# A change to a kernel

A Trainium2 kernel in Tile. Each change is traced through the code before it is run; then its result is given, and at the end why.

## The inputs

From the reference program:

~~~python
D_MODEL = 1024
BATCH = 1
SEQ = 256
DEPTH = 2
HEAD_DIM = 64
N_Q_A = 16
N_KV_A = 2
GROUP_A = N_Q_A // N_KV_A
WINDOW = 128
BLOCK = 128
N_H_B = 16
ROT_DIM = HEAD_DIM // 4
ROPE_THETA = 500000.0
D_FF = -(-8 * D_MODEL // (3 * 256)) * 256
N_MIXERS = 2
N_A = (DEPTH + 1) // 2
N_B = DEPTH // 2
QKV_A = (N_Q_A + 2 * N_KV_A) * HEAD_DIM
QKV_B = 3 * N_H_B * HEAD_DIM
EPS = 1e-6
DEPTH_2 = 1
D_MIX = D_MODEL
D_A = D_MIX // 2
D_B = D_MIX - D_A
N_HEADS_A = 8
HEAD_DIM_A = D_A // N_HEADS_A
N_GROUPS_B = 8
GROUP_DIM_B = D_B // N_GROUPS_B
CHUNK = 128
CONV_WIDTH = 31
D_IN = 2 * D_A + 2 * D_B
D_FF_2 = -(-8 * D_MODEL // (3 * 256)) * 256
N_MOD = 6
_drawn_inputs = setup_inputs
def setup_inputs(seed=0):
    out = dict(first_inputs(seed))
    for name, value in second_inputs(seed + 1).items():
        if name != "x":
            out[name + "_2"] = value
    return out
def setup_inputs(seed=0):
    import zlib
    import numpy as np
    out = dict(_drawn_inputs(seed))
    spreads = {}
    factors = {'ada_b': 3.793,
     'norm1_g': 4.121,
     'q_norm_a': 8.0,
     'k_norm_a': 8.0,
     'sinks_a': 6.178,
     'b_in_2': 6.057,
     'a_ln_g_2': 18.811,
     'a_ln_b_2': 43.473,
     'b_conv_b_2': 4.953,
     'b_gn_g_2': 7.866,
     'b_gn_b_2': 40.211,
     'out_norm_a_g_2': 3.547,
     'out_norm_b_g_2': 2.994,
     'a_spatial_b_2': 4.201,
     'norm2_g_2': 4.137,
     'ada_f_b_2': 2.717}
    for name, (base, spread) in spreads.items():
        noise = np.random.default_rng([zlib.crc32(name.encode()), seed]).standard_normal(out[name].shape)
        drawn = base * np.exp(spread * noise) if base else spread * noise
        out[name] = __import__('jax').numpy.asarray(drawn.astype(out[name].dtype))
    for name, factor in factors.items():
        out[name] = (out[name] * factor).astype(out[name].dtype)
    return out
~~~

## The kernel

This version passes the check below. Parts that the changes do not touch are left out, as marked.

~~~python
from contextlib import ExitStack
import numpy as np
import concourse.bass as bass
import concourse.tile as tile
from concourse import mybir
from concourse._compat import with_exitstack
F32 = mybir.dt.float32
F32R = mybir.dt.float32r
I32 = mybir.dt.int32
AF = mybir.ActivationFunctionType
ALU = mybir.AluOpType
PSUM = bass.MemoryType.PSUM
AX = mybir.AxisListType
P = 128
S = 256
D = 1024
KT = D // P
# ... lines 18 to 23 left out
LNEXP = "natural_log_exp_and_others"
SILU = "silu_and_others"
GELU = "gelu_and_others"
W = ("w", "wo", "wq")
SIGM = "sigmoid_and_others"
C_ID, C_ROPE, C_COL = 0, 128, 256
# ... lines 30 to 44 left out
def block_kernel(ctx: ExitStack, tc: tile.TileContext, T: dict, out: bass.AP):
# ... lines 46 to 48 left out
    const = ctx.enter_context(tc.tile_pool(name="const", bufs=1))
    raw_p = ctx.enter_context(tc.tile_pool(name="raw", bufs=NRAW))
    hl_p = ctx.enter_context(tc.tile_pool(name="hl", bufs=NHL))
    acc_p = ctx.enter_context(tc.tile_pool(name="accs", bufs=2))
    res = ctx.enter_context(tc.tile_pool(name="res", bufs=1))
    tmp = ctx.enter_context(tc.tile_pool(name="tmp", bufs=2))
    ps_p = ctx.enter_context(tc.tile_pool(name="ps", bufs=1, space=PSUM))
    cyc = {"tags": [0, 1, 2, 3], "used": [0, 0, 0, 0], "i": 0}
    held, adds, turns = [], [], []
# ... lines 58 to 66 left out
    def ps(name, tag=None, hold=False):
        if tag is None:
            tag = min((i for i in cyc["tags"] if i not in held), key=lambda i: cyc["used"][i])
        if any(e[0] == tag for e in adds):
            flush_adds()
        cyc["i"] += 1
        cyc["used"][tag] = cyc["i"]
        cyc["tag"] = tag
        if hold:
            held.append(tag)
        return ps_p.tile([P, 512], F32, tag=f"ps{tag}", name=name)
    def accs(name):
        return [ps_p.tile([P, 2, 256], F32, tag=f"acc{b}", name=f"{name}{b}") for b in range(4)]
    items = []
    state = {"dma": 0, "prep": 0, "half": 0}
    ready = []
    def issue_dma():
# ... lines 84 to 88 left out
        t = raw_p.tile([P, 2048], F32, tag="raw", name=f"raw{j}")
        v = t[:, :it["a"] * it["b"]].rearrange("p (a b) -> p a b", a=it["a"])
        if it["kind"] == "wo":
            for h, s in enumerate(it["src"]):
                sp.dma_start(v[64 * h:64 * h + 64], s)
        elif it["kind"] == "adaS":
            for g in range(2):
                sp.dma_start(t.rearrange("p (k g f) -> p k g f", k=8, g=2)[:, :, g], it["src"][:, :, g])
        else:
            sp.dma_start(v, it["src"])
        it["t"] = t
    def half(name):
        return (hl_p.tile([P, 1024], F32R, tag="hi", name="hi" + name),
                hl_p.tile([P, 1024], F32R, tag="lo", name="lo" + name))
    def split_w(hi, lo, src, later=None):
        act.activation(hi, src, AF.Copy)
        low = lambda: dve.tensor_tensor(lo, src, hi.bitcast(F32), op=ALU.subtract)
        low() if later is None else later.append(low)
    def prep_one(later=None, kinds=("adaS", "ada") + W):
        j = state["prep"]
        while j < state["dma"] and (items[j].get("done") or items[j]["kind"] not in kinds):
# ... lines 110 to 116 left out
        if kind == "wq":
            hi, lo = half(f"q{j}")
            for a in range(2):
                src = t[:, a * 512:(a + 1) * 512].rearrange("p (t d) -> p t d", d=64)
                oh, ol = (x.rearrange("p (t a d) -> p t a d", a=2, d=64)[:, :, a, :] for x in (hi, lo))
                split_w(oh, ol, src, later)
            hi2, lo2 = half(f"k{j}")
            split_w(hi2[:, :256], lo2[:, :256], t[:, D:1280], later)
            ready.append((hi, lo))
            ready.append((hi2, lo2))
        elif kind in W:
            h = state["half"]
            hi, lo = half(f"{j}_{h}")
            split_w(hi, lo, t[:, h * 1024:(h + 1) * 1024], later)
            ready.append(tuple(x.rearrange("p (a b) -> p a b", a=it["a"] // 2) for x in (hi, lo)))
# ... lines 132 to 138 left out
    def finish(it, later=None):
        it["done"] = True
        while state["prep"] < len(items) and items[state["prep"]].get("done"):
            state["prep"] += 1
            issue_dma() if later is None else later.append(issue_dma)
    def prep(n=3):
        n = min(n, NHL - len(ready))
        while n > 0:
            k = prep_one()
            if k is None:
                return
            n -= k in W
    def get():
        tick()
        while len(ready) < 2:
            if prep_one() is None:
                assert prep_one(kinds=("adap",)) is not None
        return ready.pop(0), ready.pop(0)
# ... lines 157 to 161 left out
    def wk(w, k, per, cols):
        hi, lo = w[k // per]
        return hi[:, k % per, cols], lo[:, k % per, cols]
    fillers = []
    def fill(n):
        for _ in range(min(n, len(fillers))):
            fillers.pop(0)()
# ... lines 169 to 171 left out
    invf, eps, halfpi, eps64 = (cst[:, C_COL + i:C_COL + i + 1] for i in range(4))
# ... lines 173 to 181 left out
    colC = const.tile([P, P], F32, name="colC")
# ... lines 183 to 187 left out
    C0, C1, C2, C3, C4, C5, C6, C7 = 0, 16, 32, 36, 40, 44, 48, 52
    cond = const.tile([P, 16], F32, name="cond")
    bias_of = {"f0": colC[:, C0:C0 + 8], "f1": colC[:, C0 + 8:C0 + 16]}
# ... lines 191 to 194 left out
    groups, mods, open_groups, gtag = {}, {}, [], {}
    ones32 = const.tile([P, 32], F32, name="ones32")
    sel2 = const.tile([P, 2], F32, name="sel2")
    def mod(key):
        while key not in mods:
            if adds or turns:
                tick()
            elif fillers:
                fill(1)
            elif prep_one() is None:
                assert prep_one(kinds=("adap",)) is not None
        return mods[key]
    def columns(key, rows4):
        m = const.tile([P, 8], F32, name=f"mod_{key}")
        row = tmp.tile([P, 256], F32, tag="h32", name="adarow", bufs=4)
        act.activation(row, rows4[:, :256], AF.Copy)
        def turn():
            r = ps(f"cols_{key}")
            for h in range(2):
                pe.transpose(r[:, h * P:(h + 1) * P], row[:, h * P:(h + 1) * P], ident)
            def add():
                dve.tensor_tensor(m.rearrange("p (q h) -> p h q", h=2),
                                  r[:, :256].rearrange("p (h x) -> p h x", h=2)[:, :, 0:P:32],
                                  bias_of[key].rearrange("p (q h) -> p h q", h=2), op=ALU.add)
                mods[key] = m
            adds.append((cyc["tag"], add))
        turns.append([2, turn])
    def ada_item(key, src, col0, j, c0, kind):
        on_pe = kind == "adap"
        def run(t):
            if j == 0:
                if key in ("02", "03"):
                    groups[key] = ps_p.tile([P, 512], F32, tag="acc0", name=f"accp_{key}")
                elif on_pe:
                    groups[key] = ps(f"accp_{key}", hold=True)
                else:
                    while len(open_groups) > 1:
                        fill(1)
                    open_groups.append(key)
                    groups[key] = acc_p.tile([P, 1024], F32, tag="acc", name=f"acc_{key}")
            g = groups[key]
            for k in range(2):
                i = c0 + 2 * j + k
                tk = t[:, k * 1024:(k + 1) * 1024]
                if on_pe:
                    for q in range(4):
                        pe.matmul(g[32 * q:32 * q + 32, :256], cond[:, i:i + 1].to_broadcast([P, 32]), tk[:, q * 256:(q + 1) * 256],
                                  start=(j == 0 and k == 0), stop=(j == 3 and k == 1), skip_group_check=True)
                elif j == 0 and k == 0:
                    dve.tensor_scalar(g, tk, cond[:, i:i + 1], None, op0=ALU.mult)
                else:
# ... lines 246 to 251 stand in the diff
                def reduce():
                    r = ps(f"red_{key}")
                    for q in range(4):
                        pe.matmul(r[32 * q:32 * q + 32, :256], ones32, g[:, q * 256:(q + 1) * 256], skip_group_check=True)
                    open_groups.remove(key)
                    columns(key, r)
                fillers.append(reduce)
            if j == 0 and on_pe and key not in ("02", "03"):
                gtag[key] = cyc["tag"]
        return dict(kind=kind, a=2, b=1024, run=run,
                    src=src[j * 256:(j + 1) * 256, col0:col0 + 1024].rearrange("(k p) n -> p k n", p=P))
    ada_w, wqkv = T["ada_w"], T["wqkv_a"][0]
    hh = [None] * KT
    def new_h(kt):
        hi = res.tile([P, 256], F32R, tag=f"hh{kt}", name=f"hh{kt}")
        lo = res.tile([P, 256], F32R, tag=f"hl{kt}", name=f"hl{kt}")
        return hi, lo
    opair = {}
    def new_o(t):
        if t % 2 == 0:
            for n in "hl":
                opair[n] = res.tile([P, 2, 256], F32R, tag=f"o{n}{t // 2}", name=f"o{n}{t // 2}")
        return opair["h"][:, t % 2], opair["l"][:, t % 2]
    def h_stage1(kt, A, r):
        t = tmp.tile([P, 256], F32, tag="h32", name="h32", bufs=4)
        dve.scalar_tensor_tensor(t, xk(kt), A, r, op0=ALU.mult, op1=ALU.mult)
        return t
    def h_stage2(kt, t, B):
        hi, lo = new_h(kt)
        act.activation(hi, t, AF.Identity, bias=B)
        dve.scalar_tensor_tensor(lo, t, B, hi.bitcast(F32), op0=ALU.add, op1=ALU.subtract)
        hh[kt] = (hi, lo)
    start_r = {}
    def adaS_run(kt):
        def run(t):
# ... lines 287 to 294 left out
            act.activation(row, pr[:, :P], AF.Copy)
            def finish():
                pm = ps(f"adaSp{kt}")
                pe.matmul(pm[:, 0:2], row, sel2)
                m = tmp.tile([P, 3], F32, tag="adaSm", name=f"adaSm{kt}")
                dve.tensor_tensor(m[:, 0:2], pm[:, 0:2], colA[:, A2 + kt:A2 + kt + 9:8], op=ALU.add)
                dve.scalar_tensor_tensor(m[:, 2:3], m[:, 1:2], 1.0, colA[:, A3 + kt:A3 + kt + 1],
                                         op0=ALU.add, op1=ALU.mult)
# ... lines 303 to 306 left out
    def adaS_item(kt):
        return dict(kind="adaS", a=8, b=256, run=adaS_run(kt),
                    src=ada_w[0].rearrange("(k p) (g f) -> p k g f", p=P, f=D)[:, :, 0:2, kt * P:(kt + 1) * P])
    def wq_item(kt):
        return dict(kind="wq", a=1, b=1280, src=wqkv[kt * P:(kt + 1) * P, :].rearrange("p (a b) -> p a b", a=1))
    items += [adaS_item(0), wq_item(0), adaS_item(1)]
    for kt in range(1, KT):
        items.append(wq_item(kt))
        if kt + 1 < KT:
            items.append(adaS_item(kt + 1))
    def kp(w, c0, kind="w"):
        return dict(kind=kind, a=8, b=256, src=w[:, c0:c0 + 256].rearrange("(k p) n -> p k n", p=P))
    def rp(w, r):
        return dict(kind="w", a=2, b=1024, src=w[r * 256:(r + 1) * 256, :].rearrange("(k p) n -> p k n", p=P))
    seq = []
    wo = T["wo_a"][0]
    for j in range(4):
        seq.append(dict(kind="wo", a=2, b=1024,
                        src=[wo[o + j * P:o + (j + 1) * P, :].rearrange("(k p) n -> p k n", p=64) for o in (0, 512)]))
# ... lines 326 to 334 left out
    n_b1 = len(seq)
    for j in range(4):
        for part in range(3):
            seq.append(kp(T["wqkv_b"][0], part * D + j * 256, "w" if j + part else "wr"))
    for j in range(4):
        seq.append(rp(T["wo_b"][0], j))
    n_ffn1 = len(seq)
    ffn_seq(T["w_gate"][1], 0, T["w_up"][1], 0, T["w_down"][1])
# ... lines 343 to 349 stand in the diff
    ffn_seq(wfi, 0, wfi, FF, T["w_ffn_out_2"][0])
    n_end = len(seq)
    plan = []
    def place(keys, at, kind="ada"):
        for i, pos in enumerate(at):
            key = keys[i // 4]
            if key[0] == "f":
                src, g, c0 = T["ada_f_w_2"], int(key[1]), 8
            elif key[0] == "2":
                src, g, c0 = T["ada_w_2"][0], int(key[1]), 8
            else:
                src, g, c0 = ada_w[int(key[0])], int(key[1]), 0
            plan.append((pos, ada_item(key, src, g * D, i % 4, c0, kind)))
    def spread(keys, lo, hi, kind="ada"):
        n = 4 * len(keys)
        place(keys, [lo + (hi - lo) * (i + 0.5) / n for i in range(n)], kind)
# ... lines 366 to 372 stand in the diff
    pi = 0
    for n, s in enumerate(seq):
        while pi < len(plan) and plan[pi][0] <= n:
            items.append(plan[pi][1])
            pi += 1
        items.append(s)
# ... lines 379 to 383 left out
    def resid_bank(b, acc, g):
        for i in range(2):
            n = 2 * b + i
            dve.scalar_tensor_tensor(xT[b][:, i], acc[b][:, i], g[:, n:n + 1], xT[b][:, i],
                                     op0=ALU.mult, op1=ALU.add)
# ... lines 389 to 394 left out
        if b == 2:
            s2 = tmp.tile([P, 2, 256], F32, tag="sqs", name="sqs", bufs=1)
            dve.tensor_tensor(s2, nst[0], nst[1], op=ALU.add)
            nst["s"] = s2
        elif b == 3:
            dve.tensor_tensor(nst["s"], nst["s"], nst[2], op=ALU.add)
            nst["l"] = sq
        nst[b] = sq
    def rstd_of(pm, shape, tag):
        r = tmp.tile(shape, F32, tag=tag, name=tag)
        act.activation(r, pm, AF.Ln, bias=eps)
        act.activation(r, r, AF.Exp, scale=-0.5)
        return r
    def on_pe(n=1):
        tick()
        for _ in range(n):
            prep_one(kinds=("adap",))
    def mean_sq(f1=1, f2=2):
        pm = ps("msq")
        fill(f1)
        for i, (t, j) in enumerate(((nst["s"], 0), (nst["s"], 1), (nst["l"], 0), (nst["l"], 1))):
            pe.matmul(pm[:, :256], ones1k, t[:, j], start=(i == 0), stop=(i == 3))
        r = rstd_of(pm[:, :256], [P, 256], "rstd")
        fill(f2)
        return r
    def norm_h(r, A, B):
        ts_ = {}
        for kt in range(KT + 1):
            if kt < KT:
                ts_[kt] = h_stage1(kt, A[:, kt:kt + 1], r)
            if kt > 0:
                h_stage2(kt - 1, ts_[kt - 1], B[:, kt - 1:kt])
    def scale_cols(name, sc, gain):
# ... lines 428 to 436 stand in the diff
    def chunk_nat(o, w):
        for tb in range(2):
            t = slice(tb * P, tb * P + P)
            for k in range(KT):
                mm3(o[:, tb * 256:(tb + 1) * 256], hh[k][0][:, t], hh[k][1][:, t], wk(w, k, 4, slice(0, 256)),
                    k == 0, k == KT - 1)
    def chunk_down(acc, w, hs, first, last, tail):
        if not last:
            for k in range(2):
# ... lines 446 to 451 stand in the diff
                    for k in range(2):
                        mm3(acc[b][:, n % 2], *wk(w, k, 1, slice(n * P, (n + 1) * P)), hs[k], False, k == 1)
                tail(b)
    def advance(acc, hs, order, gkey, skey, ckey, name, gain, first=False):
        act.preload_act_table_set(LNEXP)
        g, B = mod(gkey), mod(skey)
        A = scale_cols(name, mod(ckey), gain)
        prep(2)
        w = get()
# ... lines 461 to 464 left out
        def scaled(b):
            for i in range(2):
                act.activation(ax[b][:, i, :256], xT[b][:, i], AF.Copy, scale=A[:, 2 * b + i:2 * b + i + 1])
        for b in order[:3]:
            new_ax(b)
        for j, b in enumerate(order):
            for n in (2 * b, 2 * b + 1):
                for k in range(2):
                    mm3(acc[b][:, n % 2], *wk(w, k, 1, slice(n * P, (n + 1) * P)), hs[k], first, k == 1)
            if j == 3:
                new_ax(b)
            for i in range(2):
                n = 2 * b + i
                dve.scalar_tensor_tensor(xT[b][:, i], acc[b][:, i], g[:, n:n + 1], xT[b][:, i],
                                         op0=ALU.mult, op1=ALU.add)
# ... lines 480 to 487 left out
            if j == 2:
                s2 = tmp.tile([P, 2, 256], F32, tag="sqs", name="sqs", bufs=1)
                dve.tensor_tensor(s2, sq[0], sq[1], op=ALU.add)
            elif j == 3:
                dve.tensor_tensor(s2, s2, sq[2], op=ALU.add)
        prep(2)
        it = next(x for x in items[state["prep"]:] if x["kind"] == "wr")
        wc = it["t"].rearrange("p (k n) -> p k n", k=KT)
        pp = [ps_p.tile([P, 512], F32, tag=f"acc{order[n]}", name=f"pa{n}") for n in range(2)]
        for b in order:
            for i in range(2):
                for n in range(2):
# ... lines 500 to 506 stand in the diff
                r = rstd_of(pm[:, :256], [P, 256], "rstd")
        finish(it)
        norm_h(r, A, B)
        fill(2)
        return pp, r
    def evac(p, r):
        t = tmp.tile([P, 256], F32, tag="h32", name="pr", bufs=4)
        dve.tensor_tensor(t, p[:, :256], r, op=ALU.mult)
# ... lines 515 to 517 left out
    def ffn(start, hooks={}):
        pend = None
        for i in range(NCH):
# ... lines 521 to 523 left out
            if i == 0:
                pp, r = start
                act.preload_act_table_set(SILU)
                for n in range(2):
                    t, c = evac(pp[n], r)
                    act.activation(sg[:, n * 256:(n + 1) * 256], t, AF.Silu, bias=c)
            else:
                w = get()
                pg = ps("pg")
                chunk_mm(pg, w, False)
                act.activation(sg, pg, AF.Silu)
            prep()
            w = get()
            pu = ps("pu")
            chunk_mm(pu, w, i == 0)
            m = res.tile([P, 2, 256], F32, tag=f"ol{2 + i % 2}", name="m")
            m2 = m.rearrange("p a b -> p (a b)")
            for n in range(2):
                s = slice(n * 256, n * 256 + 256)
                dve.tensor_tensor(m2[:, s], sg[:, s], pu[:, s], op=ALU.mult)
# ... lines 544 to 546 left out
            prep()
            if i == 1:
                acc = accs("ff")
            if pend is not None:
                chunk_down(acc, get(), pend, i == 1, False, None)
                prep()
            pend = [(mh[:, k], ml[:, k]) for k in range(2)]
        return acc, pend
    with tc.manual_schedule():
        xn0 = [acc_p.tile([P, 1024], F32, tag="acc", name=f"xn{j}") for j in range(2)]
        act.dma_start(stA[A0:A0 + 8, :], rows(T["c"][0]))
        act.dma_start(stA[A1:A1 + 8, :], rows(T["c_2"][0]))
        act.preload_act_table_set(SILU)
# ... lines 560 to 580 left out
        for c, n in ((C2, "b_conv_b_2"), (C3, "b_gn_g_2"), (C4, "b_gn_b_2"), (C5, "out_norm_a_g_2"), (C6, "out_norm_b_g_2")):
# ... lines 582 to 600 left out
        ssq = tmp.tile([P, 2], F32, tag="lv", name="ssq", bufs=1)
        junk = hl_p.tile([P, 1024], F32R, tag="hi", name="junk").bitcast(F32)
        px = accs("px")
        act.activation(junk, xn0[0], AF.Square, accum_out=ssq[:, 0:1])
        act.activation(cond, colA[:, 0:16], AF.Silu)
# ... lines 606 to 609 left out
        dve.tensor_scalar(ang, posf, invf, None, op0=ALU.mult)
        dve.tensor_scalar(posf, ang, 1.0 / TWO_PI, MAGIC, op0=ALU.mult, op1=ALU.add)
        dve.tensor_scalar(posf, posf, -MAGIC, None, op0=ALU.add)
# ... lines 613 to 615 left out
        for cc in (c1, c2, c3):
            dve.scalar_tensor_tensor(ang, posf, -cc, ang, op0=ALU.mult, op1=ALU.add)
# ... lines 618 to 622 left out
        act.activation(cosT, ang, AF.Sin, scale=-1.0, bias=halfpi)
        act.preload_act_table_set(LNEXP)
        for j in range(2):
            for kt in range(KT):
# ... lines 627 to 633 left out
        act.activation(ssq, ssq, AF.Ln, scale=1.0 / D, bias=eps)
        act.activation(ssq, ssq, AF.Exp, scale=-0.5)
        prep_one()
        pm = ps("rrow")
        for j in range(2):
            dg = tmp.tile([P, P], F32, tag="h32", name="rdiag", bufs=4)
            dve.tensor_scalar(dg, ident, ssq[:, j:j + 1], None, op0=ALU.mult)
            pe.matmul(pm[:, j * P:(j + 1) * P], ones1k, dg)
        start_r["r"] = tmp.tile([P, 256], F32, tag="rstd", name="rstd0")
        act.activation(start_r["r"], pm[:, :256], AF.Copy, scale=float(D))
# ... lines 644 to 651 left out
        cyc["tags"] = [0, 1, 2]
        for kt in range(KT):
            w = get()
            for n in range(2):
                mm3(kv[:, n * 256:(n + 1) * 256], *(x[:, n * P:(n + 1) * P] for x in w[1]), hh[kt],
                    kt == 0 and n == 0, kt == KT - 1)
            if kt + 1 < KT:
                start_r[kt + 1]()
                prep_one()
            for t in range(8):
                mm3(qacc[t // 2][:, t % 2], *(x[:, t * P:(t + 1) * P] for x in w[0]), hh[kt],
                    kt == 0 and t % 2 == 0, kt == KT - 1)
            if kt + 2 < KT:
                prep_one()
            if kt == 3:
                pt = ps("stCt")
                pe.transpose(pt[:, :54], stC[:54, :], ident[:54, :54])
                dve.tensor_copy(colC[:, :54], pt[:, :54])
            if kt == 5:
# ... lines 671 to 679 left out
                pool.tensor_scalar(cosG, cosT, colC[:, C7:C7 + 1], 0.0, op0=ALU.mult, op1=ALU.add)
                Pg = tmp.tile([P, P], F32, tag="rp2", name="Pg", bufs=1)
                pool.tensor_scalar(Pg, ropeP, colC[:, C7:C7 + 1], 0.0, op0=ALU.mult, op1=ALU.add)
# ... lines 683 to 688 left out
                pool.tensor_scalar(nsnk, snk2, -1.0, 0.0, op0=ALU.mult, op1=ALU.add)
# ... lines 690 to 696 left out
        qR = [tmp.tile([P, 2, 256], F32, tag=f"qR{b}", name=f"qR{b}", bufs=1) for b in range(4)]
        fac = tmp.tile([P, 8, 4], F32, tag="fac", name="fac", bufs=1)
        nfac = tmp.tile([P, 8, 4], F32, tag="nfac", name="nfac", bufs=1)
        def rope1(b):
            src = qacc[b].rearrange("p a b -> p (a b)")
# ... lines 702 to 706 left out
        def rope2(b, qs, sq):
            def bank(i):
                return ps_p.tile([P, 512], F32, tag=f"acc{i}", name="rope")
# ... lines 710 to 729 left out
        pm, pr = ps("kms"), ps("krot")
# ... lines 731 to 761 left out
        def stage_max(t, scs):
# ... lines 763 to 765 left out
            for a in range(2):
                sm = tmp.tile([P, 3 * P], F32, tag=("az", "spl")[a], name=f"sm{a}", bufs=3)
                for qb, s in QB:
                    c = 2 * qb + a
                    dve.tensor_tensor_reduce(sm[:, s], scs[a][:, s], mask[:, s], 1.0, NEG,
                                             op0=ALU.add, op1=ALU.max, accum_out=m4[:, c:c + 1])
                sms.append(sm)
            stat[t] = (m4, sms)
        def stage_bias(t):
            m4, sms = stat[t]
            nb = tmp.tile([P, 4], F32, tag="nb", name="nb")
            dve.tensor_tensor(nb, m4, nfac[:, t], op=ALU.mult)
            dve.tensor_tensor(nb, nb, nsnk[:, 4 * t:4 * t + 4], op=ALU.min)
            es = tmp.tile([P, 4], F32, tag="es", name="es")
            dve.tensor_tensor(es, nb, snk2[:, 4 * t:4 * t + 4], op=ALU.add)
            stat[t] = (nb, es, sms)
        def stage_exp(t):
            nb, es, sms = stat[t]
            l4 = tmp.tile([P, 4], F32, tag="l4", name="l4")
            act.activation(es, es, AF.Exp)
            for a in range(2):
                for qb, s in QB:
                    c = 2 * qb + a
                    act.activation(sms[a][:, s], sms[a][:, s], AF.Exp, scale=fac[:, t, c:c + 1], bias=nb[:, c:c + 1],
                                   accum_out=l4[:, c:c + 1])
            stat[t] = (l4, es, sms)
        def stage_scale(t):
            l4, es, sms = stat[t]
            l = tmp.tile([P, 4], F32, tag="lsum", name="lsum")
            dve.tensor_tensor(l, l4, es, op=ALU.add)
            rl = tmp.tile([P, 4], F32, tag="rl", name="rl")
            dve.reciprocal(rl, l)
            for a in range(2):
                for qb, s in QB:
                    c = 2 * qb + a
                    if SC[a]:
                        dve.tensor_scalar(sms[a][:, s], sms[a][:, s], rl[:, c:c + 1], None, op0=ALU.mult)
                    else:
                        act.activation(sms[a][:, s], sms[a][:, s], AF.Copy, scale=rl[:, c:c + 1])
        def stage_tr(t):
            _, _, sms = stat.pop(t)
            pts = []
            for a in range(2):
# ... lines 809 to 812 left out
                act.activation(ptb, pp[:, :3 * P], AF.Copy)
                pts.append(ptb)
            ptr_[t] = pts
        def stage_pv(t):
# ... lines 817 to 822 left out
            hi, lo = new_o(t)
            act.activation(hi, po[:, :256], AF.Copy)
            dve.tensor_tensor(lo, po[:, :256], hi.bitcast(F32), op=ALU.subtract)
            oA[t] = (hi, lo)
        yacc, wo_q = [], []
        def wo_chunk(j):
            box = {}
            def piece(k, n0):
                def f():
                    if not yacc:
                        yacc.extend(accs("ya"))
                    if not box:
                        box["w"] = get()
# ... lines 836 to 843 left out
        on_pe(2)
        scs = stage_scores(0)
        later = []
        order = ("a", "a", "w", "", "w", "", "w", "w", "", "")
        for t in range(10):
# ... lines 849 to 858 left out
            if t < 3:
                on_pe()
# ... lines 861 to 878 left out
            for what in order[t]:
                if what == "a":
                    on_pe()
# ... lines 882 to 895 left out
        act.activation(identr, ident, AF.Copy)
# ... lines 897 to 902 left out
        act.activation(smask, gen, AF.Copy)
# ... lines 904 to 908 left out
        act.activation(tri, gen[:, 0:2 * P], AF.Copy)
        ntri, nones = tri[:, 0:P], tri[:, P:2 * P]
        oB = [None] * 8
        def group_steps(g, qg, kg, vg, zalloc):
            st = {}
            def s1(h):
                def f():
                    zt = st["z", h] = zalloc(h)
                    sl = slice((h % 2) * 64, (h % 2) * 64 + 64)
                    q, k = qg[:, h // 2], kg[:, h // 2]
                    pe.matmul(zt[:, 0:256], k[sl, 0:P], q[sl, :], start=True, stop=False, skip_group_check=True)
                    pe.matmul(zt[:, 256:384], k[sl, P:256], q[sl, P:256], start=False, stop=False, skip_group_check=True)
                    pe.matmul(zt[:, 0:384], identr, smask, start=False, stop=False, skip_group_check=True)
                    az = tmp.tile([P, 384], F32, tag="az", name="az", bufs=3)
                    act.activation(az, zt[:, :384], AF.Abs)
                    act.activation(az, az, AF.Exp, scale=-1.0)
                    act.activation(az, az, AF.Ln, bias=1.0)
                    dve.scalar_tensor_tensor(az, zt[:, :384], 0.0, az, op0=ALU.max, op1=ALU.add)
                    sh = tmp.tile([P, 384], F32R, tag="spl", name="sph", bufs=3)
                    sl_ = tmp.tile([P, 384], F32R, tag="spll", name="spll", bufs=2)
                    split_w(sh, sl_, az)
                    st["sp", h] = (sh, sl_)
                return f
            def s2(h):
                def f():
                    zt = st["z", h]
                    for i, s in enumerate(st["sp", h]):
                        pe.matmul(zt[:, :384], ntri, s, start=False, stop=False, skip_group_check=True)
                        pe.matmul(zt[:, P:256], nones, s[:, 256:384], start=False, stop=(i == 1), skip_group_check=True)
                    am = tmp.tile([P, 384], F32, tag="am", name="am", bufs=3)
                    act.activation(am, zt[:, :384], AF.Exp)
                    st["am", h] = am
                return f
            def s3(h):
                def f():
                    if h % 2 == 0:
                        st["po"] = ps("pob")
                    po, am = st["po"], st["am", h]
                    sl = slice((h % 2) * 64, (h % 2) * 64 + 64)
                    cs = slice(h * 64, h * 64 + 64)
                    pe.matmul(po[sl, :256], vg[:, 0, cs], am[:, 0:256], start=True, stop=False, skip_group_check=True)
                    pe.matmul(po[sl, P:256], vg[:, 1, cs], am[:, 256:384], start=False, stop=True, skip_group_check=True)
                    if h % 2 == 1:
                        t = 2 * g + h // 2
                        hi, lo = new_o(t)
                        act.activation(hi, po[:, :256], AF.Copy)
# ... lines 955 to 961 stand in the diff
        def run_steps(n):
# ... lines 963 to 968 stand in the diff
                    t, c = evac(start[0][n], start[1])
                    act.activation(qg[:, n], t, AF.Identity, bias=c)
                    act.activation(qg[:, n], qg[:, n], AF.Copy, scale=0.125)
            else:
                w = get()
# ... lines 974 to 992 stand in the diff
            vg = tmp.tile([P, 2, 256], F32, tag="vg", name="vg")
            act.activation(vg.rearrange("p a b -> p (a b)"), pvv, AF.Copy)
# ... lines 995 to 1009 stand in the diff
            pool.memset(ypad[i][:, 0:30], 0.0)
        wsT = res.tile([P, 8, P], F32, tag="wsT", name="wsT")
        bsT = tmp.tile([P, 4, P], F32, tag="vg", name="bsT")
        brow = [tmp.tile([P, 512], F32, tag="kg" if i < 2 else "vg", name=f"brow{i}") for i in range(3)]
        wsn = []
        def spatial_load():
            wsn[:] = [tmp.tile([P, 4, P], F32, tag=f"qR{i}", name=f"wsn{i}", bufs=1) for i in range(2)]
# ... lines 1017 to 1020 left out
            pool.dma_start(brow[0], T["b_in_2"][0, 512:1024].partition_broadcast(P))
            pool.dma_start(brow[1], T["a_ln_g_2"][0].partition_broadcast(P))
            pool.dma_start(brow[2], T["a_ln_b_2"][0].partition_broadcast(P))
        def spatial_turn():
            for h2 in range(2):
# ... lines 1026 to 1028 left out
                act.activation(wsT[:, 4 * h2:4 * h2 + 4].rearrange("p a b -> p (a b)"), pw, AF.Copy)
# ... lines 1030 to 1033 left out
        act.preload_act_table_set(SIGM)
        conv_q = []
        yc = [tmp.tile([P, 2, 256], F32, tag=f"yc{i}", name=f"yc{i}", bufs=1) for i in range(2)]
        def ycv(i):
            return yc[i // 2][:, i % 2]
        def taps(n):
            for _ in range(min(n, len(conv_q))):
                i, j = conv_q.pop(0)
                w = colD[:, 4 * j + i:4 * j + i + 1]
                src = ypad[i][:, j:j + S]
                if j == 0:
# ... lines 1045 to 1061 stand in the diff
        for j in range(2):
            if j == 0:
                vals = []
                for n in range(2):
                    t, c = evac(start[0][n], start[1])
                    dve.tensor_tensor(c, c, binc(8 + n), op=ALU.add)
                    vals.append((t, c))
            else:
                w = get()
                pval = ps("pval")
# ... lines 1072 to 1078 stand in the diff
            sgt = tmp.tile([P, 512], F32, tag="sg", name="sgt")
            for n in range(2):
                i = 2 * j + n
# ... lines 1082 to 1113 stand in the diff
            pe.matmul(pm, bd64, y2)
            dve.tensor_tensor(y2, y2, pm, op=ALU.subtract)
            sq = tmp.tile([P, 512], F32, tag="qg", name="gsq")
            act.activation(sq, y2, AF.Square)
            return sq
        def gn2(j, sq):
            y2 = yc[j].rearrange("p a b -> p (a b)")
            pm2 = ps("gvar")
# ... lines 1122 to 1187 stand in the diff
        start = advance(acc, [oB[6], oB[7]], (0, 1, 2, 3), "22", "23", "24", "A2_2", colB[:, B3:B3 + 8])
        acc, pend = ffn(start)
        act.preload_act_table_set(LNEXP)
        g = mod("25")
        chunk_down(acc, get(), pend, False, True, lambda b: resid_bank(b, acc, g))
        r = mean_sq()
        A = scale_cols("A_f", mod("f1"), colB[:, B4:B4 + 8])
        Bf = mod("f0")
        ob = [acc_p.tile([P, 1024], F32, tag="acc", name=f"ob{j}") for j in range(2)]
        for b in range(4):
            po = ps("pout")
            for i in range(2):
                kt = 2 * b + i
                t = h_stage1(kt, A[:, kt:kt + 1], r)
                act.activation(t, t, AF.Identity, bias=Bf[:, kt:kt + 1])
                for j in range(2):
                    pe.transpose(po[:, j * 256 + i * P:j * 256 + (i + 1) * P], t[:, j * P:(j + 1) * P], ident)
            for j in range(2):
# ... lines 1206 to 1208 left out
                else:
                    act.activation(o, po[:, 256:512], AF.Copy)
# ... lines 1211 to 1219 left out
def kernel(**inputs):
# ... lines 1221 to 1224 left out
    for name in _INS:
        a = np.ascontiguousarray(inputs[name])
        arrays[f"in_{name}_dram"] = a
        T[name] = nc.dram_tensor(f"in_{name}_dram", a.shape, mybir.dt.from_np(a.dtype), kind="ExternalInput").ap()
    c = constants()
    arrays["const_dram"] = c
    T["const"] = nc.dram_tensor("const_dram", c.shape, F32, kind="ExternalInput").ap()
# ... lines 1232 to 1236 left out
~~~

## The check

Each version is built for the chip and then run in the instruction-level simulator with its race detector on. The run must end, and the outputs must be finite and agree with the reference within bounds. A version can fail by a data race, a semaphore race, a deadlock, NaN or inf, wrong values, a read of memory that it has not written, or a refusal by the build. The simulator fills memory that was never written with NaN and refuses most reads of bytes that still belong to an earlier tile. Tile gives a tile its slot at its first write; tiles of one tag take their slots in the order in which the code first writes them, while other ready work may be reordered; a deadlock over slots is found when the kernel is built.

## Change 1, to the kernel above

~~~diff
--- before.py
+++ after.py
@@ -246,6 +246,7 @@
                     dve.scalar_tensor_tensor(g, tk, cond[:, i:i + 1], g, op0=ALU.mult, op1=ALU.add)
             if j == 3 and on_pe:
                 if key not in ("02", "03"):
+                    cyc["used"][gtag[key]] = cyc["i"]
                     held.remove(gtag.pop(key))
                 columns(key, g)
             elif j == 3:
@@ -343,7 +344,7 @@
     n_b2 = len(seq)
     for c0 in (1024, 1536, 1280, 1792, 512, 768, 0, 256):
         seq.append(kp(T["w_in_2"][0], c0, "wr" if c0 == 1024 else "w"))
-    for j in range(4):
+    for j in (2, 3, 0, 1):
         seq.append(rp(T["w_out_2"][0], j))
     n_ffn2 = len(seq)
     wfi = T["w_ffn_in_2"][0]
@@ -366,7 +367,7 @@
     place(["02", "03"], [0] * 8, "adap")
     place(["04"], (1, 2, 2, 3))
     spread(["05", "10", "11", "12", "13"], n_ffn0 + 2, n_b1 - 5)
-    spread(["14", "15", "20", "21"], n_b1 + 1, n_ffn1 - 3, "adap")
+    place(["14", "15", "20", "21"], [n_b1 + i for i in (3, 3, 4, 5, 6, 6, 7, 8, 9, 9, 10, 11, 12, 12, 13, 14)], "adap")
     spread(["22", "23", "24", "25"], n_ffn1 + 3, n_b2 - 4)
     spread(["f0", "f1"], n_ffn2 + 3, n_end - 6)
     plan.sort(key=lambda e: e[0])
@@ -428,9 +429,9 @@
         a = const.tile([P, KT], F32, name=name)
         dve.scalar_tensor_tensor(a, sc, 1.0, gain, op0=ALU.add, op1=ALU.mult)
         return a
-    def chunk_mm(o, w, kouter):
+    def chunk_mm(o, w, kouter, ns=(0, 1)):
         order = ([(k, n) for k in range(KT) for n in range(2)] if kouter else
-                 [(k, n) for n in range(2) for k in range(KT)])
+                 [(k, n) for n in ns for k in range(KT)])
         for k, n in order:
             mm3(o[:, n * 256:(n + 1) * 256], *wk(w, k, 4, slice(n * P, (n + 1) * P)), hh[k],
                 k == 0 and (n == 0 or not kouter), k == KT - 1)
@@ -446,6 +447,8 @@
                 for n in range(8):
                     mm3(acc[n // 2][:, n % 2], *wk(w, k, 1, slice(n * P, (n + 1) * P)), hs[k],
                         first and k == 0 and n % 2 == 0, False)
+                if tail and k == 0:
+                    tail(k)
         else:
             for b in range(4):
                 for n in (2 * b, 2 * b + 1):
@@ -500,7 +503,9 @@
                     pe.matmul(pp[n][:, :258], wc[:, 2 * b + i, n * P:(n + 1) * P], ax[b][:, i],
                               start=b == order[0] and i == 0, stop=b == order[3] and i == 1, skip_group_check=True)
             if b == order[0]:
+                at = order[0 if fillers else 1]
                 fill(2)
+            if b == at:
                 pm = ps("msq")
                 for i, t in enumerate((s2[:, 0], s2[:, 1], sq[3][:, 0], sq[3][:, 1])):
                     pe.matmul(pm[:, :256], ones1k, t, start=(i == 0), stop=(i == 3))
@@ -955,7 +960,7 @@
                         dve.tensor_tensor(lo, po[:, :256], hi.bitcast(F32), op=ALU.subtract)
                         oB[t] = (hi, lo)
                 return f
-            return [s1(0), s1(1), s2(0), s1(2), s2(1), s3(0), s1(3), s2(2), s3(1), s2(3), s3(2), s3(3)]
+            return [s1(0), s1(1), s2(0), s2(1), s1(2), s1(3), s3(0), s3(1), s2(2), s2(3), s3(2), s3(3)]
         def zacc(h):
             return ps_p.tile([P, 512], F32, tag=f"acc{h}", name="zacc")
         steps = []
@@ -963,6 +968,7 @@
             for _ in range(min(n, len(steps))):
                 steps.pop(0)()
         for g in range(4):
+            run_steps(2)
             qg = tmp.tile([P, 2, 256], F32, tag="qg", name="qg")
             if g == 0:
                 for n in range(2):
@@ -974,19 +980,19 @@
                 pq = ps("pq")
                 chunk_mm(pq, w, False)
                 act.activation(qg.rearrange("p a b -> p (a b)"), pq, AF.Copy, scale=0.125)
-            run_steps(2)
             prep()
-            on_pe()
-            run_steps(2)
+            run_steps(4)
+            if g > 0:
+                on_pe()
             w = get()
             pk = ps("pk")
             chunk_mm(pk, w, g == 0)
             kg = tmp.tile([P, 2, 256], F32, tag="kg", name="kg")
             act.activation(kg.rearrange("p a b -> p (a b)"), pk, AF.Copy)
-            run_steps(2)
             prep()
-            on_pe()
-            run_steps(2)
+            run_steps(4)
+            if g > 0:
+                on_pe()
             w = get()
             pvv = ps("pvv")
             chunk_nat(pvv, w)
@@ -995,15 +1001,14 @@
             run_steps(2)
             prep()
             on_pe(2)
-            run_steps(99)
             steps = group_steps(g, qg, kg, vg, (lambda h: ps("zps")) if g == 3 else zacc)
         acc = accs("yb")
+        run_steps(2)
         for j in range(3):
-            run_steps(2)
-            chunk_down(acc, get(), [oB[2 * j], oB[2 * j + 1]], j == 0, False, None)
-            run_steps(2)
+            chunk_down(acc, get(), [oB[2 * j], oB[2 * j + 1]], j == 0, False, (lambda k: run_steps(2)) if j == 2 else None)
+            run_steps(4 if j < 2 else 0)
             prep()
-        run_steps(99)
+            on_pe()
         start = advance(acc, [oB[6], oB[7]], (0, 1, 2, 3), "12", "13", "14", "A2_1", colA[:, A5 + 8:A5 + 16])
         ypad = [tmp.tile([P, 30 + S], F32, tag=("az", "az", "az", "spl")[i], name=f"yp{i}", bufs=3) for i in range(4)]
         for i in range(4):
@@ -1045,17 +1050,24 @@
                     dve.tensor_scalar(ycv(i), src, w, colC[:, C2 + i:C2 + i + 1], op0=ALU.mult, op1=ALU.add)
                 else:
                     dve.scalar_tensor_tensor(ycv(i), src, w, ycv(i), op0=ALU.mult, op1=ALU.add)
-        def conv_pe(i):
+        def conv_pe(i, mid):
             pc = ps("pc")
             for j in range(31):
                 dt, nb = (("rp0", 1), ("adaS", 2), ("rp1", 1), ("adaS", 2), ("rp2", 1))[j % 5]
                 dg = tmp.tile([P, P], F32, tag=dt, name="dg", bufs=nb)
                 w = colD[:, 4 * j + i:4 * j + i + 1]
-                if j % 2 == 0:
+                if j > 14 and j % 2 == 1:
                     act.activation(dg, ident, AF.Copy, scale=w)
                 else:
                     pool.tensor_scalar(dg, ident, w, 0.0, op0=ALU.mult, op1=ALU.add)
                 pe.matmul(pc[:, :256], dg, ypad[i][:, j:j + S], start=(j == 0), stop=(j == 30))
+                if j == 12:
+                    mid()
+                if j % 4 == 2:
+                    prep(1)
+                taps(1)
+            return pc
+        def conv_out(i, pc):
             act.activation(ycv(i), pc[:, :256], AF.Identity, bias=colC[:, C2 + i:C2 + i + 1])
         def binc(c):
             return colC[:, C1 + c:C1 + c + 1]
@@ -1072,7 +1084,7 @@
                 chunk_mm(pval, w, False)
                 vals = [(pval[:, n * 256:(n + 1) * 256], binc(10 + n)) for n in range(2)]
             prep()
-            taps(8)
+            taps(4)
             w = get()
             pgt = ps("pgt")
             chunk_mm(pgt, w, j == 0)
@@ -1082,32 +1094,41 @@
                 s = slice(n * 256, n * 256 + 256)
                 act.activation(sgt[:, s], pgt[:, s], AF.Sigmoid, bias=binc(12 + i))
                 dve.scalar_tensor_tensor(ypad[i][:, 30:], *vals[n], sgt[:, s], op0=ALU.add, op1=ALU.mult)
-            prep()
             if j == 0:
                 conv_q = [(i, jj) for jj in range(31) for i in (0, 1)]
-            taps(8)
-        act.preload_act_table_set(GELU)
+            else:
+                act.preload_act_table_set(GELU)
+            prep()
+            taps(4)
         v2 = [acc_p.tile([P, 512], F32, tag="acc", name=f"v2{i}") for i in range(2)]
+        st6 = tmp.tile([P, 2, 6], F32, tag="st6", name="st6", bufs=1)
+        mv = tmp.tile([P, 2, 2], F32, tag="mv", name="mv", bufs=1)
+        lv = tmp.tile([P, 2], F32, tag="lv", name="lv", bufs=1)
         for j in range(2):
             w = get()
             pvv = ps("pv2")
             chunk_nat(pvv, w)
             for tb in range(2):
-                vv = v2[tb][:, j * 256:(j + 1) * 256]
-                dve.tensor_tensor(vv, pvv[:, tb * 256:(tb + 1) * 256], brow[0][:, j * 256:(j + 1) * 256], op=ALU.add)
-                act.activation(vv, vv, AF.Gelu)
-            prep()
-            taps(8)
-        conv_pe(2)
-        uT = [tmp.tile([P, 2, 256], F32, tag=f"qR{j}", name=f"uT{j}", bufs=1) for j in range(2)]
-        st6 = tmp.tile([P, 2, 6], F32, tag="st6", name="st6", bufs=1)
-        mv = tmp.tile([P, 2, 2], F32, tag="mv", name="mv", bufs=1)
+                dve.tensor_tensor(v2[tb][:, j * 256:(j + 1) * 256], pvv[:, tb * 256:(tb + 1) * 256],
+                                  brow[0][:, j * 256:(j + 1) * 256], op=ALU.add)
+            def v_act():
+                for tb in range(2):
+                    vv = v2[tb][:, j * 256:(j + 1) * 256]
+                    act.activation(vv, vv, AF.Gelu)
+                if j == 1:
+                    act.preload_act_table_set(LNEXP)
+            prep(1)
+            conv_out(2 + j, conv_pe(2 + j, v_act))
         for tb in range(2):
             dve.bn_stats(st6[:, tb], v2[tb])
             dve.bn_aggr(mv[:, tb], st6[:, tb])
-        taps(8)
-        conv_pe(3)
+        act.activation(lv, mv[:, :, 1], AF.Ln, bias=eps)
+        act.activation(lv, lv, AF.Exp, scale=-0.5)
         taps(99)
+        for tb in range(2):
+            dve.tensor_scalar(v2[tb], v2[tb], mv[:, tb, 0:1], lv[:, tb:tb + 1], op0=ALU.subtract, op1=ALU.mult)
+            dve.tensor_tensor(v2[tb], v2[tb], brow[1], op=ALU.mult)
+            dve.tensor_tensor(v2[tb], v2[tb], brow[2], op=ALU.add)
         def gn1(j):
             pm = ps("gmean")
             y2 = yc[j].rearrange("p a b -> p (a b)")
@@ -1122,66 +1143,79 @@
             pe.matmul(pm2, bd64, sq)
             r = rstd_of(pm2, [P, 512], "sg")
             dve.tensor_tensor(y2, y2, r, op=ALU.mult)
-        def half_norm(src, gcols, t0):
+        def norm_sum(src, before=None):
             pm = ps("hms")
             for j in range(2):
+                if before:
+                    before(j)
                 sq = tmp.tile([P, 2, 256], F32, tag="sq", name="sqh")
                 act.activation(sq, src[j], AF.Square)
                 for n in range(2):
                     pe.matmul(pm[:, :256], ones512, sq[:, n], start=(j == 0 and n == 0), stop=(j == 1 and n == 1))
+            return pm
+        def norm_apply(src, pm, gcols, t0):
             r = rstd_of(pm[:, :256], [P, 256], "rstd")
             for i in range(4):
                 h = tmp.tile([P, 256], F32, tag="h32", name="h32", bufs=4)
                 dve.scalar_tensor_tensor(h, src[i // 2][:, i % 2], colC[:, gcols + i:gcols + i + 1], r,
                                          op0=ALU.mult, op1=ALU.mult)
-                t = t0 + i
-                hi, lo = new_o(t)
+                hi, lo = new_o(t0 + i)
                 split_w(hi, lo, h)
-                oB[t] = (hi, lo)
+                oB[t0 + i] = (hi, lo)
+        uT = [tmp.tile([P, 2, 256], F32, tag=f"qR{j}", name=f"uT{j}", bufs=1) for j in range(2)]
         ya = [tmp.tile([P, 2, 256], F32, tag=f"qR{2 + j}", name=f"ya{j}", bufs=1) for j in range(2)]
-        for j in range(2):
-            w = get()
-            pu = ps("pu2")
-            chunk_mm(pu, w, False)
-            for n in range(2):
-                act.activation(uT[j][:, n], pu[:, n * 256:n * 256 + 256], AF.Gelu, bias=binc(2 * j + n))
-            if j == 1:
-                act.preload_act_table_set(LNEXP)
-            prep()
-        lv = tmp.tile([P, 2], F32, tag="lv", name="lv", bufs=1)
-        act.activation(lv, mv[:, :, 1], AF.Ln, bias=eps)
-        act.activation(lv, lv, AF.Exp, scale=-0.5)
-        for tb in range(2):
-            dve.tensor_scalar(v2[tb], v2[tb], mv[:, tb, 0:1], lv[:, tb:tb + 1], op0=ALU.subtract, op1=ALU.mult)
-            dve.tensor_tensor(v2[tb], v2[tb], brow[1], op=ALU.mult)
-            dve.tensor_tensor(v2[tb], v2[tb], brow[2], op=ALU.add)
+        w = get()
+        pu = ps_p.tile([P, 512], F32, tag="acc0", name="pu2")
+        chunk_mm(pu, w, False, (0,))
         gq = [gn1(j) for j in range(2)]
+        chunk_mm(pu, w, False, (1,))
+        prep(1)
         for j in range(2):
             gn2(j, gq[j])
-        for j in range(2):
-            pm = ps("mix")
+        act.preload_act_table_set(SILU)
+        w = get()
+        pu1 = ps_p.tile([P, 512], F32, tag="acc1", name="pu2")
+        chunk_mm(pu1, w, False)
+        def mix(j):
+            pmx = ps("mix")
             for n in range(2):
                 for hf in range(2):
                     h = 4 * j + 2 * n + hf
                     for cb in range(2):
-                        pe.matmul(pm[hf * 64:hf * 64 + 64, n * 256 + cb * P:n * 256 + (cb + 1) * P],
+                        pe.matmul(pmx[hf * 64:hf * 64 + 64, n * 256 + cb * P:n * 256 + (cb + 1) * P],
                                   v2[cb][:, h * 64:h * 64 + 64], wsT[:, h], start=(n == 0 and cb == 0),
                                   stop=(n == 1 and cb == 1), skip_group_check=True)
             for n in range(2):
                 bsb = bsT[:, 2 * j + n:2 * j + n + 1, :].to_broadcast([P, 2, P])
                 t4 = ya[j][:, n].rearrange("p (c t) -> p c t", c=2)
-                dve.tensor_tensor(t4, pm[:, n * 256:(n + 1) * 256].rearrange("p (c t) -> p c t", c=2), bsb, op=ALU.add)
+                dve.tensor_tensor(t4, pmx[:, n * 256:(n + 1) * 256].rearrange("p (c t) -> p c t", c=2), bsb, op=ALU.add)
+        def silu_y(j):
+            for i in (2 * j, 2 * j + 1):
+                act.activation(ycv(i), ycv(i), AF.Silu, scale=colC[:, C3 + i:C3 + i + 1],
+                               bias=colC[:, C4 + i:C4 + i + 1])
+        mix(0)
+        pm = norm_sum(yc, silu_y)
+        mix(1)
+        act.preload_act_table_set(LNEXP)
+        for j, p in enumerate((pu, pu1)):
+            act.activation(uT[j].rearrange("p a b -> p (a b)"), p, AF.Copy)
+        prep(1)
+        norm_apply(yc, pm, C6, 0)
+        prep(2)
+        act.preload_act_table_set(GELU)
+        for j in range(2):
+            for n in range(2):
+                act.activation(uT[j][:, n], uT[j][:, n], AF.Gelu, bias=binc(2 * j + n))
             dve.tensor_tensor(ya[j], ya[j], uT[j], op=ALU.mult)
-        half_norm(ya, C5, 0)
-        act.preload_act_table_set(SILU)
-        for i in range(4):
-            act.activation(ycv(i), ycv(i), AF.Silu, scale=colC[:, C3 + i:C3 + i + 1], bias=colC[:, C4 + i:C4 + i + 1])
-        act.preload_act_table_set(LNEXP)
         acc = accs("yo")
         chunk_down(acc, get(), [oB[0], oB[1]], True, False, None)
-        half_norm(yc, C6, 4)
-        prep()
-        chunk_down(acc, get(), [oB[2], oB[3]], False, False, None)
+        def other_half(k):
+            if k == 0:
+                pm = norm_sum(ya)
+                act.preload_act_table_set(LNEXP)
+                prep(1)
+                norm_apply(ya, pm, C5, 4)
+        chunk_down(acc, get(), [oB[2], oB[3]], False, False, other_half)
         prep()
         chunk_down(acc, get(), [oB[4], oB[5]], False, False, None)
         prep()
~~~

### Trace

1. Hunks in order.
 - ada_item: `cyc["used"][gtag[key]] = cyc["i"]` when a held PSUM tag is let go.
 - seq: the row blocks of `w_out_2` load as 2, 3, 0, 1.
 - plan: keys 14, 15, 20, 21 at `n_b1` + 3..14 as "adap".
 - `chunk_mm` gains `ns`; `chunk_down` calls `tail(k)` after k == 0 when not last.
 - `advance`: the msq matmuls come after `order[0]` or `order[1]`.
 - `group_steps` has a new order; `run_steps` and `on_pe` are moved; the two `run_steps(99)` go.
 - `conv_pe` is split into `conv_pe(i, mid)` and `conv_out`; other engines build `dg`; `taps` and `prep` go inside.
 - Table loads, `st6`, `mv`, `lv` move earlier; the Gelu of v moves later, into `v_act`.
 - `half_norm` splits into `norm_sum` and `norm_apply`; `pu2` moves to tags acc0 and acc1; `yc` feeds oB[0..3] and `ya` feeds oB[4..7].

2. Are all twelve steps of each group run? In loop g the calls are 2 + 4 + 4 + 2 = 12, all before `steps = group_steps(...)`. At g = 0 the list is empty. Group 3: `run_steps(2)` before the loop, 4 after j = 0, 4 after j = 1, 2 in the tail of j = 2, again 12. The list `[oB[2 * j], oB[2 * j + 1]]` for j = 2 is built at the call and needs oB[4] and oB[5], which group 2 set in loop g = 3. oB[6] comes at index 7 (`s3(1)`), oB[7] at index 11, in the tail, before `advance`. Closed.

3. Do the new step order's tiles fit their rings? The order is s1(0) s1(1) | s2(0) s2(1) s1(2) s1(3) | s3(0) s3(1) s2(2) s2(3) | s3(2) s3(3). `spll` has two slots: s1(0), s1(1) fill both, s2(0) and s2(1) read them before s1(2) writes. `spl` and `az` have three, `am` has three with at most two live. `pob` is opened in s3(0) and finished in s3(1), always inside one `run_steps`. For qg, kg, vg with two slots, group g writes the slot of g-2, whose last reader ran in loop g-1. The tags acc0..acc3 of group 2 are last read in loop g = 3, before "yb" is written. Closed.

4. Can group 3's z banks be reused too early, since `ps("zps")` shares tags with held accumulators? `on_pe` counts: end of g = 0 gives 14.0, 14.1; g = 1 gives 14.2, 14.3, 15.0, 15.1; g = 2 gives 15.2, 15.3, 20.0, 20.1; g = 3 gives 20.2, 20.3, 21.0, 21.1; j = 0 gives 21.2; j = 1 gives 21.3. So key 21 holds one tag through z0..z3. With four tags, three are free: z0, z1 take two. After s2(0) and s2(1) have read them, z2 and z3 take the two least recent tags, and s3(0) takes the remaining one for `pob`. s2(2), s2(3) follow with no further `ps`. A `cols_20` turn queued in loop g = 3 fires by its ticks before or just after z0 and z1, and takes the third tag. No live z is chosen. This needs `cyc["tags"]` back at four entries after `kv` is done; the printed start is four, the narrowing to [0, 1, 2] is printed, the restoring line is left out. With three tags `pob` would land on z2; this stays an open risk.

5. Is the released tag safe? `columns(key, g)` emits the read `act.activation(row, rows4[:, :256], AF.Copy)` at once, before another `ps`. The new `used` value only makes the tag the latest. `gtag[key]` is read before `pop`. Closed.

6. `advance`: `at` is set in the first trip (b == order[0]) before `if b == at`, for either value. `r` exists before `norm_h`. sq[3] was written in the earlier loop. Closed.

7. Does w_out match its activations? Rows 512..767 are loaded first and meet oB[0], oB[1]; `norm_apply(yc, pm, C6, 0)` writes oB[0..3] from the B half with `out_norm_b_g`. Rows 0..511 meet oB[4..7], from `ya` with C5. The order of `w_in` is untouched: 1536, 1280, 1792, then 512, 768 for v, then 0, 256 for pu, one `get` for each as before. Closed.

8. Conv. `conv_q` holds 62 taps on i = 0, 1, whose ypad rows are written in j = 0. Taken: 4, 4, 4, then 31, then the rest, and `taps(99)` clears any left. conv_pe(2) and conv_pe(3) read ypad[2], ypad[3], written in j = 1. `pc` stays open over `mid`, `prep(1)`, `taps(1)`; none of them allocates by `ps`, since `prep` leaves "adap" and fillers alone. Tag rp0 has one slot and each `dg` is read by its matmul before the next writer. `pool.tensor_scalar` works on SBUF only, as GpSimd must. `v_act` is called in the same trip that defines it, so its j is right. Closed.

9. Do the activation tables hold each function? Sigmoid under SIGM for j = 0 and 1, GELU loaded after the last one; Gelu at j == 12 of both convolutions; LNEXP after the second, then `lv` and gn2's Ln and Exp; SILU for `silu_y`; LNEXP before `norm_apply(yc...)`; GELU for uT; LNEXP before `norm_apply(ya...)`. Copy, Identity and Square stand between; the Trainium skill's ScalarE page says cheap functions appear in every set as filler. Closed.

10. `pu` in acc0: half n = 0, then gn1, then half n = 1 with a new start. Does that start destroy half 0? The Trainium skill's PSUM page says `first_mm` clears bits, not data, over the bank; half 0 is finished, so its data stay. The same w is used and no `prep` lies between. acc1 last held `pp[0]`, evacuated at j = 0, acc0 the ffn accumulator, read in `advance`, and "yo" is written after the two Copy evacuations into uT. The bias comes with Gelu afterwards, and each column 2*j + n is the old one. Closed.

11. `hms` from `norm_sum(yc, silu_y)` lives over mix(1) and `prep(1)`: one further `ps`, so with four tags no reuse. gn1 and gn2 follow all convolution writes of yc. `silu_y(j)` writes both columns of yc[j] before its Square.

12. `other_half` runs inside `chunk_down` after k = 0 while w[1] is still wanted. Could `prep(1)` take w[1]'s slot? After `get`, ready holds at most NHL - 2; one new half takes at most the slot of w[0], whose reads are emitted. ready plus w[1] is then at most NHL. oB[2], oB[3] sit in pair 1, and `norm_apply(ya, pm, C5, 4)` writes pairs 2 and 3. The acc banks are apart from the ps tags. Closed.

13. v2 fills both slots of the acc_p tag until mix(1). Could f0 be prepared before that? Its first item lies past `n_ffn2 + 3`, seven items beyond `w_in`, and `prep` is bounded by NHL halves, two to an item; NHL is left out, but such a lead would need over a dozen slots. Keys 22..25 end before `n_b2 - 4` and their reduces run in fills as before. uT and ya reuse qR0..3 after wsn is read.

14. Weighing: no fault is shown by the printed lines. The riskiest new access is `pob` and z2/z3 of group 3 beside the held tag of key 21; the pick `min(... if i not in held ...)` over four tags closes it, with the left-out restoration as the remaining doubt, which would be a slot deadlock. The forecast is a pass.

Verdict before the run: it passes the check (chance of passing: 77 in 100).

### Result

The version passed the check.

## Why change 1 passed

A near version deadlocked:

~~~text
DeadlockException: Deadlock detected!
Tile raw179_8677 (needed by I-8678, InstDMACopy from kernel.py::98) is waiting for a slot of tag 'raw' of pool 'raw' (bufs=5); all of that tag's slots are held by raw174_8064, raw175_8133, raw176_8204, raw177_8269, raw178_8448.
Tile gvar_8667 (needed by I-8668, InstMatmult from kernel.py::1142) is waiting for a slot of tag 'ps1' of pool 'ps' (bufs=1); all of that tag's slots are held by pu2_8602.
If the tiles on a line above must be live at the same time, raise bufs= for their tag or give some of them another tag.
  line 1257, in kernel: with tile.TileContext(nc) as tc:
~~~

From that version to this one (the hunks that bear on the fault; 5 others are left out):

~~~diff
--- before.py
+++ after.py
@@ -1162,27 +1165,17 @@
         uT = [tmp.tile([P, 2, 256], F32, tag=f"qR{j}", name=f"uT{j}", bufs=1) for j in range(2)]
         ya = [tmp.tile([P, 2, 256], F32, tag=f"qR{2 + j}", name=f"ya{j}", bufs=1) for j in range(2)]
-        def gelu_u(j, pu):
-            for n in range(2):
-                act.activation(uT[j][:, n], pu[:, n * 256:n * 256 + 256], AF.Gelu, bias=binc(2 * j + n))
         w = get()
-        pu0 = ps("pu2")
-        chunk_mm(pu0, w, False, (0,))
+        pu = ps_p.tile([P, 512], F32, tag="acc0", name="pu2")
+        chunk_mm(pu, w, False, (0,))
         gq = [gn1(j) for j in range(2)]
-        chunk_mm(pu0, w, False, (1,))
+        chunk_mm(pu, w, False, (1,))
+        prep(1)
         for j in range(2):
             gn2(j, gq[j])
-        prep(2)
         act.preload_act_table_set(SILU)
         w = get()
-        pu1 = ps("pu2")
+        pu1 = ps_p.tile([P, 512], F32, tag="acc1", name="pu2")
         chunk_mm(pu1, w, False)
-        for i in range(4):
-            act.activation(ycv(i), ycv(i), AF.Silu, scale=colC[:, C3 + i:C3 + i + 1], bias=colC[:, C4 + i:C4 + i + 1])
-        act.preload_act_table_set(GELU)
-        pm = norm_sum(yc)
-        gelu_u(0, pu0)
-        gelu_u(1, pu1)
-        act.preload_act_table_set(LNEXP)
-        for j in range(2):
+        def mix(j):
             pmx = ps("mix")
             for n in range(2):
@@ -1197,14 +1190,31 @@
                 t4 = ya[j][:, n].rearrange("p (c t) -> p c t", c=2)
                 dve.tensor_tensor(t4, pmx[:, n * 256:(n + 1) * 256].rearrange("p (c t) -> p c t", c=2), bsb, op=ALU.add)
+        def silu_y(j):
+            for i in (2 * j, 2 * j + 1):
+                act.activation(ycv(i), ycv(i), AF.Silu, scale=colC[:, C3 + i:C3 + i + 1],
+                               bias=colC[:, C4 + i:C4 + i + 1])
+        mix(0)
+        pm = norm_sum(yc, silu_y)
+        mix(1)
+        act.preload_act_table_set(LNEXP)
+        for j, p in enumerate((pu, pu1)):
+            act.activation(uT[j].rearrange("p a b -> p (a b)"), p, AF.Copy)
+        prep(1)
         norm_apply(yc, pm, C6, 0)
+        prep(2)
+        act.preload_act_table_set(GELU)
         for j in range(2):
+            for n in range(2):
+                act.activation(uT[j][:, n], uT[j][:, n], AF.Gelu, bias=binc(2 * j + n))
             dve.tensor_tensor(ya[j], ya[j], uT[j], op=ALU.mult)
         acc = accs("yo")
-        prep(2)
         chunk_down(acc, get(), [oB[0], oB[1]], True, False, None)
-        pm = norm_sum(ya)
-        norm_apply(ya, pm, C5, 4)
-        prep()
-        chunk_down(acc, get(), [oB[2], oB[3]], False, False, None)
+        def other_half(k):
+            if k == 0:
+                pm = norm_sum(ya)
+                act.preload_act_table_set(LNEXP)
+                prep(1)
+                norm_apply(ya, pm, C5, 4)
+        chunk_down(acc, get(), [oB[2], oB[3]], False, False, other_half)
         prep()
         chunk_down(acc, get(), [oB[4], oB[5]], False, False, None)
~~~

The riskiest change is keeping the product of the `w_in_2` columns from 0 (`pu`) alive while both group norms run. The line that keeps it right is `pu = ps_p.tile([P, 512], F32, tag="acc0", name="pu2")`, with `acc1` for `pu1`. These explicit tags lie outside the rotation of `ps()`. The last tenant of acc1, `pp[0]`, was evacuated at j = 0, that of acc0, the ffn accumulator, was read in `advance`, and the Copy evacuations into `uT` come before `accs("yo")` writes both tags again.

The near version took `pu0 = ps("pu2")`, and its first reader, `gelu_u(0, pu0)`, came after both `gn2` calls. `ps()` picks the least recently used tag; it skips only tags in `held`, and `pu2` was not there. After `pu2` come two `gmean` and two `gvar` allocations. With four tags the fifth call returns to `pu2`'s tag. The message says just that: `gvar_8667` waits for `ps1`, held by `pu2_8602`. Which of the two `gvar` tiles it was is not named; likely the second. The line about `raw179_8677` is likely a consequence of the stall.

The rule comes from the code and the message: each `ps` tag has one slot (`bufs=1`), so under `tc.manual_schedule()` a tile whose reader is written, on its engine, behind work that waits for the next tenant of its tag can never be released.

On a chip. No chip run of this version is shown, and a pass in the simulator leaves that open.

The trace in hindsight. The forecast was right; steps 10 and 11 decided it for the near version's place: `pu` in `acc0`, and one `ps` call during `hms`. Step 10 tested the start flag and the old tenants, not the rotation over `gvar`; step 14 ranked `pob` as riskiest.

Step 8, "prep leaves "adap" and fillers alone", is false for fillers: an "ada" item at j == 0 runs `while len(open_groups) > 1: fill(1)`, and `reduce` calls `ps`.

Step 13, "seven items beyond `w_in`", counts only up to the mark `n_ffn2 + 3`: four `w_out` items and at least four more precede f0, so at least eight, and its conclusion stands.

Steps 4 and 13 rested on left-out lines (the tag list's restoration, the DMA lead, NHL). The pass settles those doubts for this build.

To carry over. When a change keeps a PSUM tile from a least-recently-used rotation unread across other work, count the rotation's allocations up to its last reader against the number of tags, or check that its tag is outside the rotation and is evacuated before its next tenant.
